# A change to a kernel

A Trainium2 kernel in raw Bass. Each change is traced through the code before it is run; then its result is given, and at the end why.

## The inputs

From the reference program:

~~~python
D_MODEL = 1024
BATCH = 1
SEQ = 1024
DEPTH = 1
DEC_BATCH = 1
DEC_SEQ = 512
PAST_LEN = 128
D_FF = 2816
N_HEADS_A = 8
N_KV_A = 2
HEAD_DIM_A = 64
GROUP_A = N_HEADS_A // N_KV_A
WINDOW = 128
BLOCK = 128
N_HEADS_B = 8
Q_LORA = 256
KV_LORA = 128
NOPE_B = 64
ROPE_B = 32
QK_DIM_B = NOPE_B + ROPE_B
V_DIM_B = 64
ROPE_THETA = 10000.0
EPS = 1e-6
A_Q = N_HEADS_A * HEAD_DIM_A
A_KV = N_KV_A * HEAD_DIM_A
IN_WIDTH = A_Q + 2 * A_KV + Q_LORA + KV_LORA + ROPE_B
MIX_WIDTH = N_HEADS_A * HEAD_DIM_A + N_HEADS_B * V_DIM_B
N_MOD = 9
kernel_name = "hymba_swa_mla_macaron_adaln_encoder"
_drawn_inputs = setup_inputs
def setup_inputs(seed: int = 0) -> dict:
    key = jax.random.key(seed)
    ks = jax.random.split(key, 32)
    f32 = jnp.float32
    def nrm(k, shape, std):
        return jax.random.normal(k, shape, f32) * std
    def gain(k, dim):
        return 1.0 + 0.02 * jax.random.normal(k, (DEPTH, dim), f32)
    L = DEPTH
    return {
        "x_prompt": nrm(ks[0], (BATCH, SEQ, D_MODEL), 1.0),
        "x_sample": nrm(ks[1], (DEC_BATCH, DEC_SEQ, D_MODEL), 1.0),
        "c_prompt": nrm(ks[2], (BATCH, D_MODEL), 1.0),
        "c_sample": nrm(ks[3], (DEC_BATCH, D_MODEL), 1.0),
        "ada_w": nrm(ks[4], (L, D_MODEL, N_MOD * D_MODEL), D_MODEL ** -0.5),
        "ada_b": nrm(ks[5], (L, N_MOD * D_MODEL), 0.02),
        "ffn1_norm": gain(ks[6], D_MODEL),
        "ffn1_wg": nrm(ks[7], (L, D_MODEL, D_FF), D_MODEL ** -0.5),
        "ffn1_wu": nrm(ks[8], (L, D_MODEL, D_FF), D_MODEL ** -0.5),
        "ffn1_wd": nrm(ks[9], (L, D_FF, D_MODEL), D_FF ** -0.5),
        "mix_norm": gain(ks[10], D_MODEL),
        "w_in": nrm(ks[11], (L, D_MODEL, IN_WIDTH), D_MODEL ** -0.5),
        "swa_q_norm": gain(ks[12], HEAD_DIM_A),
        "swa_k_norm": gain(ks[13], HEAD_DIM_A),
        "swa_sink": nrm(ks[14], (L, N_HEADS_A), 0.5),
        "mla_q_lora_norm": gain(ks[15], Q_LORA),
        "mla_w_uq": nrm(ks[16], (L, Q_LORA, N_HEADS_B * QK_DIM_B), Q_LORA ** -0.5),
        "mla_kv_lora_norm": gain(ks[17], KV_LORA),
        "mla_w_ukv": nrm(ks[18], (L, KV_LORA, N_HEADS_B * (NOPE_B + V_DIM_B)), KV_LORA ** -0.5),
        "mla_q_norm": gain(ks[19], QK_DIM_B),
        "mla_k_norm": gain(ks[20], QK_DIM_B),
        "w_out": nrm(ks[21], (L, MIX_WIDTH, D_MODEL), MIX_WIDTH ** -0.5),
        "ffn2_norm": gain(ks[22], D_MODEL),
        "ffn2_wg": nrm(ks[23], (L, D_MODEL, D_FF), D_MODEL ** -0.5),
        "ffn2_wu": nrm(ks[24], (L, D_MODEL, D_FF), D_MODEL ** -0.5),
        "ffn2_wd": nrm(ks[25], (L, D_FF, D_MODEL), D_FF ** -0.5),
        "final_norm": gain(ks[26], D_MODEL),
    }
def setup_inputs(seed=0):
    import zlib
    import numpy as np
    out = dict(_drawn_inputs(seed))
    spreads = {}
    factors = {'ffn1_norm': 6.682,
     'mix_norm': 8.0,
     'swa_q_norm': 8.0,
     'swa_k_norm': 8.0,
     'swa_sink': 8.0,
     'mla_q_lora_norm': 8.0,
     'mla_kv_lora_norm': 8.0,
     'mla_q_norm': 8.0,
     'mla_k_norm': 8.0,
     'ffn2_norm': 7.522,
     'final_norm': 2.823}
    for name, (base, spread) in spreads.items():
        noise = np.random.default_rng([zlib.crc32(name.encode()), seed]).standard_normal(out[name].shape)
        drawn = base * np.exp(spread * noise) if base else spread * noise
        out[name] = __import__('jax').numpy.asarray(drawn.astype(out[name].dtype))
    for name, factor in factors.items():
        out[name] = (out[name] * factor).astype(out[name].dtype)
    return out
~~~

## The kernel

This version passes the check below. Parts that the changes do not touch are left out, as marked.

~~~python
from contextlib import ExitStack
import concourse.bass as bass
import numpy as np
from concourse import mybir
F32 = mybir.dt.float32
F32R = mybir.dt.float32r
BF16 = mybir.dt.bfloat16
ALU = mybir.AluOpType
ACT = mybir.ActivationFunctionType
AX_X = mybir.AxisListType.X
P = 128
D = 1024
KD = D // P
S_PROMPT, S_SAMPLE = 1024, 512
TOK = S_PROMPT + S_SAMPLE
CH = 512
NCH = TOK // CH
NT = TOK // P
TPC = CH // P
F = 2816
FT = F // P
# ... lines 22 to 24 left out
HA, KVA, DA = 8, 2, 64
HB, NOPE, ROPE, VB = 8, 64, 32, 64
QKB = NOPE + ROPE
# ... lines 28 to 32 left out
ROW_KVL = ROW_QL + QL // P
ROW_QN = ROW_KVL + 1
# ... lines 35 to 41 stand in the diff
ADA_PER = (NJ - ADA_FIRST) // ADA_ITS
ADA_AT = (1, 3, 4, 7, 8, 9)
def build(nc, io):
    with ExitStack() as ctx:
        def sem(name):
            return ctx.enter_context(nc.semaphore(name))
        def sb(scope, name, shape, dt=F32):
            return scope.enter_context(nc.sbuf_tensor(name, shape, dt))
        PS = ctx.enter_context(nc.psum_tensor("PS", [P, 8, 512], F32))
        ident = sb(ctx, "ident", [P, P])
        ones = sb(ctx, "ones", [P, P])
        eps_col = sb(ctx, "eps_col", [P, 3])
        par = sb(ctx, "par", [P, NROW])
        mod = sb(ctx, "mod", [P, NJ, NCH])
# ... lines 56 to 61 stand in the diff
                if offset:
                    e.enter_context(nc.sbuf_tensor(f"pad_{items[0][0]}", [P, offset // 4], F32))
                return [e.enter_context(nc.sbuf_tensor(name, shape, dt)) for name, shape, dt in items]
        HW = 2 * KD * TOK * 4
# ... lines 66 to 89 left out
        sA = ExitStack()
# ... lines 91 to 98 stand in the diff
        sH.close()
        sS = ExitStack()
        sb(sS, "o_swa_hi", [P, KD // 2, TOK], F32R)
# ... lines 102 to 108 stand in the diff
        mbuf, esink, rden, mask, ident16, sink = placed(HW + 58560, [
            ("mbuf", [P, MR, QKB + 8], F32), ("esink", [P, MR, 4], F32), ("rden", [P, 2, 4], F32),
            ("mask", [P, 2, P], BF16), ("ident16", [P, P], BF16), ("sink", [P, HA], F32)])
        uq_hi, uq_lo, ukv_hi, ukv_lo, win_hi, win_lo = placed(0, [
            ("uq_hi", [P, 2, HB * QKB], F32R), ("uq_lo", [P, 2, HB * QKB], F32R),
            ("ukv_hi", [P, HB * (NOPE + VB)], F32R), ("ukv_lo", [P, HB * (NOPE + VB)], F32R),
            ("win_hi", [P, KD, W_IN], F32R), ("win_lo", [P, KD, W_IN], F32R)])
# ... lines 116 to 128 left out
        hn, qT_st, ht_hi, kT_st = placed(HW, [
            ("hn", [P, KD, P], F32), ("qT_st", [QKB, 2, HB, P], F32R), ("ht_hi", [P, KD, P], F32R),
            ("kT_st", [QKB, 2, HB, P], F32R)])
        rstd_m, gw_a, gw_b, rope_in, ropeb_in, tab_a, tab_bk, tab_bq, cT_hi, cT_lo = placed(HW + 24576, [
            ("rstd_m", [P, TOK], F32), ("gw_a", [P, 2, 2, DA], F32), ("gw_b", [P, 2, 2, ROPE], F32),
# ... lines 134 to 144 stand in the diff
        scr_sw = nc.dram_tensor("scr_sw", (NT, P, 2, 5 * P), F32, kind="Internal").ap()
# ... lines 146 to 152 stand in the diff
        mix_pieces += [(w_in[k * P:(k + 1) * P, :], win_in[:, k, :], win_hi[:, k, :], win_lo[:, k, :]) for k in range(KD)]
        N_MW = len(mix_pieces)
# ... lines 155 to 184 left out
        sq_used = sem("sq_used")
# ... lines 186 to 199 left out
        acc_done = sem("acc_done")
        ffn_done = sem("ffn_done")
        out_done = sem("out_done")
        class Steps:
            made = []
            def __init__(self, owner, name, *steps):
                self.sem, self.steps, self.owner, self.i = sem(name), steps, owner, 0
                Steps.made.append(self)
            def at(self, tile, step):
                return tile * len(self.steps) + (4 * len(self.steps) + self.steps.index(step) + 1)
            def tick(self, step):
                assert self.steps[self.i % len(self.steps)] == step, (step, self.i)
                self.i += 1
                return self.sem, 1
        def start_counts(eng, owner):
            for s in Steps.made:
                if s.owner == owner:
                    eng.sem_inc(s.sem, 4 * len(s.steps))
# ... lines 218 to 225 left out
        aM = Steps("act", "act_mla", "q_copied", "v_copied", "k_square", "q_root", "k_root")
        aT = Steps("act", "act_mla_T", "qT", "kT")
        aS = Steps("act", "act_swa_T", "swT")
# ... lines 229 to 235 stand in the diff
        gM = Steps("pool", "pool_mla", "table")
# ... lines 237 to 240 left out
        scores_done, exps_done, pv_done = sem("scores_done"), sem("exps_done"), sem("pv_done")
        acc_kept, out_back = sem("acc_kept"), sem("out_back")
        den_chain, rden_ready, o_scaled = sem("den_chain"), sem("rden_ready"), sem("o_scaled")
        o_turned, o_hi_done, o_lo_done = sem("o_turned"), sem("o_hi_done"), sem("o_lo_done")
        att_set, ones_rows = sem("att_set"), sem("ones_rows")
        mw_landed = [sem(f"mw_landed{i}") for i in range(N_MW)]
        mw_hi_ready, mw_ready = sem("mw_hi_ready"), sem("mw_ready")
        rope_landed, ropeb_landed, gains_landed = sem("rope_landed"), sem("ropeb_landed"), sem("gains_landed")
        ones_set = sem("ones_set")
        va_written, sw_written, vb_written = sem("va_written"), sem("sw_written"), sem("vb_written")
        mq_written, mk_written = sem("mq_written"), sem("mk_written")
        att_consts, swa_landed = sem("att_consts"), sem("swa_landed")
        k_landed, v_landed = [sem(f"k_landed{i}") for i in range(6)], [sem(f"v_landed{i}") for i in range(2)]
# ... lines 254 to 259 stand in the diff
        y_root, y_rstd, fgain_landed = sem("y_root"), sem("y_rstd"), sem("fgain_landed")
        y_written = [sem(f"y_written{i}") for i in range(YR)]
        block = ctx.enter_context(nc.Block())
        RS, WS, DS = 2, 3, 2
        NPAIR = FT // 2
# ... lines 265 to 514 left out
        NPP = KD // 2
# ... lines 516 to 788 left out
        def tok(u):
            return bass.ds(u * P, P)
# ... lines 791 to 813 left out
            pe.wait_ge(vM.sem, vM.at(u, "k_rope"))
# ... lines 815 to 880 left out
        def act_l(act, u):
            act.wait_ge(pL.sem, pL.at(u, "latent_T"))
            act.wait_ge(pM.sem, pM.at(u - 1, "kv"))
# ... lines 884 to 887 left out
        def act_m(act, u):
# ... lines 889 to 892 left out
            act.activation(q2, PS[:, 6:8, 0:384], ACT.Copy)
            act.activation(s2_, PS[:, 6:8, 0:384], ACT.Square).then_inc(*aM.tick("q_copied"))
# ... lines 895 to 901 stand in the diff
            act.activation(m_sq[:, :, 0:NOPE], kv[:, :, 0:NOPE], ACT.Square).then_inc(*aM.tick("k_square"))
            act.activation(st[:, 16:24], st[:, 16:24], ACT.Sqrt, bias=eps_col[:, 2:3]).then_inc(*aM.tick("q_root"))
        def act_k_root(act, u):
            act.wait_ge(vM.sem, vM.at(u, "k_sum"))
            act.activation(st[:, 24:32], st[:, 24:32], ACT.Sqrt, bias=eps_col[:, 0:1], scale=1.0 / QKB) \
               .then_inc(*aM.tick("k_root"))
        def act_t(act, u):
            act.wait_ge(pT_.sem, pT_.at(u, "qT"))
            act.wait_ge(mq_written, (u - 1) * 32 + 64)
            act.activation(qT_st[:, 0, :, :].rearrange("p (b h) t -> p b (h t)", b=2), PS[0:QKB, 4:6, :], ACT.Copy,
                           scale=par[0:QKB, ROW_QN:ROW_QN + 1]).then_inc(*aT.tick("qT"))
            act.wait_ge(pT_.sem, pT_.at(u, "kT"))
            act.wait_ge(mk_written, (u - 1) * 32 + 64)
            act.activation(kT_st[:, 0, :, :].rearrange("p (b h) t -> p b (h t)", b=2), PS[0:QKB, 6:8, :], ACT.Copy,
                           scale=par[0:QKB, ROW_KN:ROW_KN + 1]).then_inc(*aT.tick("kT"))
# ... lines 917 to 952 left out
            dve.wait_ge(vZ.sem, vZ.at(u, "rot2"))
# ... lines 954 to 956 left out
            dve.wait_ge(vZ.sem, vZ.at(u, "rot1"))
# ... lines 958 to 969 left out
        def dve_m(dve, u):
            dve.wait_ge(aM.sem, aM.at(u, "q_copied"))
            dve.tensor_reduce(st[:, 16:24], m_sq[:, :, :], AX_X, ALU.add).then_inc(*vM.tick("q_sum"))
            qr, m_t = qb_sb[:, :, NOPE:QKB], m_sq[:, :, NOPE:QKB]
            hd = ROPE // 2
            dve.wait_ge(vM.sem, vM.at(u, "q_sum"))
# ... lines 976 to 979 left out
            i.then_inc(*vM.tick("rot2"))
            dve.wait_ge(vM.sem, vM.at(u, "rot2"))
            dve.tensor_tensor(qr, qr, tab_bq[:, 0:1, :].to_broadcast([P, HB, ROPE]), ALU.mult).then_inc(*vM.tick("rot1"))
            dve.wait_ge(vM.sem, vM.at(u, "rot1"))
            dve.tensor_tensor(qr, qr, m_t, ALU.add).then_inc(*vM.tick("q_rope"))
        def dve_m_norm(dve, u):
            dve.wait_ge(aM.sem, aM.at(u, "q_root"))
            dve.reciprocal(st[:, 16:24], st[:, 16:24]).then_inc(*vM.tick("q_rstd"))
# ... lines 988 to 993 stand in the diff
            dve.tensor_scalar(st[:, 24:32], st[:, 24:32], krs[:, bass.ds(u, 1)], None, ALU.add) \
               .then_inc(*vM.tick("k_sum"))
        def dve_k(dve, u):
            dve.wait_ge(aM.sem, aM.at(u, "k_root"))
            dve.reciprocal(st[:, 24:32], st[:, 24:32]).then_inc(*vM.tick("k_rstd"))
            dve.wait_ge(vM.sem, vM.at(u, "k_rstd"))
            dve.wait_ge(gZ.sem, gZ.at(u, "kr2"))
            dve.wait_ge(pT_.sem, pT_.at(u - 1, "kT"))
            kv = PS[:, 4:6, :].rearrange("p b (h c) -> p (b h) c", c=NOPE + VB)
            rk = st[:, 24:32].unsqueeze(2)
            dve.tensor_tensor(kb_sb[:, :, 0:NOPE], kv[:, :, 0:NOPE], rk.to_broadcast([P, HB, NOPE]), ALU.mult)
            dve.tensor_tensor(kb_sb[:, :, NOPE:QKB], krr[:, bass.ds(u, 1), :].to_broadcast([P, HB, ROPE]),
                              rk.to_broadcast([P, HB, ROPE]), ALU.mult).then_inc(*vM.tick("k_rope"))
        def dve_t(dve, u):
            for i, (name, lo, st_, row, written) in enumerate((("qT", "q_lo", qT_st, ROW_QN, mq_written),
# ... lines 1009 to 1011 left out
                dve.scalar_tensor_tensor(out=st_[:, 1, :, :].rearrange("p (b h) t -> p b (h t)", b=2),
                                         in0=PS[0:QKB, 4 + 2 * i:6 + 2 * i, :], scalar=par[0:QKB, row:row + 1],
                                         in1=hi.bitcast(F32), op0=ALU.mult, op1=ALU.subtract).then_inc(*vT.tick(lo))
        def pool_x(pool, u):
            static = isinstance(u, int)
            pool.wait_ge(rstd_ready, NCH + u // TPC + 1 if static else 2 * NCH)
            if not (static and u == 0):
                pool.wait_ge(gN.sem, gN.at(u - 1, "h_lo"))
                pool.wait_ge(aN.sem, aN.at(u - 1, "h_hi"))
            pool.tensor_tensor(hn[:, :, :], XT[:, :, tok(u)], rstd_m[:, None, tok(u)].to_broadcast([P, KD, P]), ALU.mult) \
# ... lines 1022 to 1029 stand in the diff
            pool.wait_ge(aN.sem, aN.at(u, "h_hi"))
            pool.tensor_tensor(ht_lo[:, :, :], hn[:, :, :], ht_hi[:, :, :].bitcast(F32), ALU.subtract) \
                .then_inc(*gN.tick("h_lo"))
        def pool_z(pool, u):
            pool.wait_ge(rope_landed, u * 16 + 16)
            pool.wait_ge(vZ.sem, vZ.at(u - 1, "rot1"))
            pool.tensor_tensor(tab_a[:, :, :, :].rearrange("p s v d -> p s (v d)"), gw_a[:, :, :, :].rearrange("p s v d -> p s (v d)"),
                               rope_in[:, 0:2 * DA].unsqueeze(1).to_broadcast([P, 2, 2 * DA]), ALU.mult)
            pool.tensor_tensor(tab_bk[:, :, :].rearrange("p v d -> p (v d)"), gw_b[:, 1, :, :].rearrange("p v d -> p (v d)"),
                               rope_in[:, 2 * DA:], ALU.mult).then_inc(*gZ.tick("tables"))
# ... lines 1040 to 1052 left out
        def pool_m(pool, u):
            pool.wait_ge(ropeb_landed, u * 16 + 16)
            pool.wait_ge(vM.sem, vM.at(u - 1, "rot1"))
            pool.tensor_tensor(tab_bq[:, :, :].rearrange("p v d -> p (v d)"), gw_b[:, 0, :, :].rearrange("p v d -> p (v d)"),
                               ropeb_in[:, :], ALU.mult).then_inc(*gM.tick("table"))
        def sp_z(sp, u):
            sp.wait_ge(aZ.sem, aZ.at(u, "z_copied"))
            sp.dma_start(scr_va[bass.ds(u, 1)].rearrange("a p c -> p (a c)"), z_sb[:, 640:768]).then_inc(va_written, 16)
        def sp_rope(sp, u):
            sp.wait_ge(gZ.sem, gZ.at(u - 1, "tables"))
            sp.dma_start(rope_in[:, :], io["rope"][bass.ds(u, 1)].rearrange("a p d -> p (a d)")).then_inc(rope_landed, 16)
        def sp_ropeb(sp, u):
# ... lines 1065 to 1067 left out
        def sp_s(sp, u):
            sp.wait_ge(vS.sem, vS.at(u, "sw_lo"))
            sp.dma_start(scr_sw[bass.ds(u, 1)].rearrange("a p i c -> p (a i c)"),
# ... lines 1071 to 1084 stand in the diff
        def turns(eng, plan, done=()):
            lags = [lag for _, lag in plan]
            lo, hi = max(lags), NT + min(lags)
            for u in range(min(lags), lo):
                for stage, lag in plan:
                    if 0 <= u - lag < NT and (stage, u - lag) not in done:
                        stage(eng, u - lag)
            with eng.Fori(lo, hi) as u:
                for stage, lag in plan:
                    stage(eng, u - lag)
            for u in range(hi, NT + max(lags)):
                for stage, lag in plan:
                    if 0 <= u - lag < NT:
                        stage(eng, u - lag)
        def mix_pe(pe):
            pe.wait_ge(mw_ready, N_MW)
# ... lines 1101 to 1112 left out
        def mix_dma(sp):
            sp.wait_ge(w_ready, PER_FFN + RS)
            gain = {"a": (DA, ("swa_q_norm", "swa_k_norm"), gw_a, 0), "b": (ROPE, ("mla_q_norm", "mla_k_norm"), gw_b, NOPE)}
            for d, names, dst, c0 in gain.values():
                for s, name in enumerate(names):
                    g, hd = io[name][0, :], d // 2
# ... lines 1119 to 1125 stand in the diff
                self.u, self.kind, self.tile0, self.keys = u, kind, tile0, keys
                self.head, self.group, self.part, self.seq = head, group, part, seq
                self.nk = len(keys)
# ... lines 1129 to 1133 left out
                self.q, self.q_sem = (q_swa, q_swa_landed) if self.swa else (q_ring, q_landed)
        units = []
        seqs = ((0, S_PROMPT // P), (S_PROMPT // P, S_SAMPLE // P))
        for first, n in seqs:
            for tile in range(first, first + n):
                for g in range(KVA):
                    keys = [k for k in (tile - 1, tile, tile + 1) if first <= k < first + n]
                    units.append(Unit(len(units), "swa", tile, keys, group=g))
        N_SWA = len(units)
        for seq, (first, n) in enumerate(seqs):
# ... lines 1144 to 1146 left out
        NU = len(units)
        steps = [(un, t) for un in units for t in range(un.nk)]
        first_step, maxes_before = {}, {}
        for un in units:
            first_step[un.u] = sum(v.nk for v in units[:un.u])
            maxes_before[un.u] = sum(v.pieces for v in units[:un.u])
# ... lines 1153 to 1158 stand in the diff
            return head % 2 if seq == 0 else 2 + head % 4
        def k_cols(seq, head):
            n = (S_PROMPT, S_SAMPLE)[seq]
# ... lines 1162 to 1164 left out
        def q_count(u):
# ... lines 1166 to 1178 stand in the diff
                    c = (2 * piece + j) * P
# ... lines 1180 to 1204 left out
        def pe_scores(pe, un, t):
            i = first_step[un.u] + t
            if i >= 2:
                pe.wait_ge(exps_done, i - 1)
            out, key = PS[:, 2 + i % 2, :], un.keys[t]
            if t == 0:
                pe.wait_ge(m_row, un.u + 1)
            if un.swa:
                g = un.group
                pe.matmul(out, swa_ka[:, key, g, :], un.q[:, un.slot, 0, :], start=True, stop=False)
                mm = pe.matmul(out, swa_kb[0:DA + 1, key, g, :], un.q[0:DA + 1, un.slot, 1, :], start=False, stop=True)
                if key != un.tile0:
                    mm = pe.matmul(out.rearrange("p (h q) -> p h q", h=4), ident16[:, :],
                                   mask[:, int(key < un.tile0):int(key < un.tile0) + 1, :].to_broadcast([P, 4, P]),
                                   start=False, stop=True, skip_group_check=True)
            else:
                c = k_cols(un.seq, un.head) + t * P
                pe.matmul(out, k_hi[0:QKB + 1, c:c + P], un.q[0:QKB + 1, un.slot, 0, :], start=True, stop=False)
                pe.matmul(out, k_hi[0:QKB, c:c + P], un.q[0:QKB, un.slot, 1, :], start=False, stop=False)
                mm = pe.matmul(out, k_lo[0:QKB, c:c + P], un.q[0:QKB, un.slot, 0, :], start=False, stop=True)
# ... lines 1225 to 1240 stand in the diff
                pe.wait_ge(o_scaled, un.u)
            for q in range(4):
                mm = pe.transpose(PS[:, 5, q * VW:(q + 1) * VW], acc[0:VW, un.rd, q * P:(q + 1) * P], ident[0:VW, 0:VW])
            mm.then_inc(out_back, 1)
# ... lines 1245 to 1248 left out
        def pe_turn(pe, un):
            if un.u in turn_no:
                k, c0 = turn_no[un.u], o_cols(un)
                pe.wait_ge(o_scaled, un.u + 1)
                if k >= 1:
                    pe.wait_ge(o_lo_done, k)
                for i in range(2 if un.swa else 4):
                    mm = pe.transpose(PS[:, 7, i * P:(i + 1) * P], o_sb[:, c0 + i * P:c0 + (i + 1) * P], ident[:, :])
                mm.then_inc(o_turned, 1)
# ... lines 1258 to 1289 stand in the diff
            act.activation(un.q[r:r + 1, un.slot, which, :], PS[r:r + 1, 6, :], ACT.Copy, scale=-1.0).then_inc(m_row, 1)
        def act_sink(act, un):
            if un.swa:
                act.wait_ge(m_placed, un.u + 1)
                act.activation(esink[:, un.m_slot, :], esink[:, un.m_slot, :], ACT.Exp).then_inc(sink_exp, 1)
# ... lines 1295 to 1303 stand in the diff
                    PS[:, 7, 0:2 * P].rearrange("p (j c) -> p j c", j=2)
            return h[:, 4 + un.head // 2, un.tile0 * P:(un.tile0 + TPC) * P], PS[:, 7, :]
        def act_turn(act, un):
            if un.u in turn_no:
                act.wait_ge(o_turned, turn_no[un.u] + 1)
                dst, src = o_place(H_hi, un)
                act.activation(dst, src, ACT.Copy).then_inc(o_hi_done, 1)
        def act_acc(act, un):
            act.wait_ge(pv_done, last_step[un.u] + 1)
            if un.u >= 2:
                act.wait_ge(out_back, un.u - 1)
            act.activation(acc[0:VW, un.rd, :], PS[0:VW, 4, :], ACT.Copy).then_inc(acc_kept, 1)
        def attention_act(act):
            for un in units[0:2]:
                act_sink(act, un)
# ... lines 1319 to 1337 stand in the diff
            if un.u >= MR:
                dve.wait_ge(m_turned, un.u - MR + 1)
            m = mbuf[:, un.m_slot, QKB:QKB + 4]
            if not un.swa:
                dve.tensor_reduce(m[:, piece:piece + 1], PS[:, 0:un.nk // 4, :].rearrange("p b c -> p (b c)"), AX_X,
                                  ALU.max).then_inc(reds_done, 1)
                return
            dve.tensor_reduce(m[:, 2 * piece:2 * piece + 2], PS[:, 0:2, 0:un.nk * P], AX_X, ALU.max).then_inc(reds_done, 1)
            if piece == 1:
                m = m.rearrange("p (e j) -> p e j", e=2)
                sk = sink[:, 4 * un.group:4 * un.group + 4].rearrange("p (j e) -> p e j", e=2)
                dve.wait_ge(reds_done, a + 1)
                dve.tensor_tensor(m.bitcast(F32R), m, sk, ALU.max).then_inc(pair_chain, 1)
                dve.wait_ge(pair_chain, un.u + 1)
                dve.tensor_tensor(esink[:, un.m_slot, :].rearrange("p (e j) -> p e j", e=2), sk, m, ALU.subtract) \
                   .then_inc(m_placed, 1)
        def dve_scale(dve, un):
            dve.wait_ge(out_back, un.u + 1)
            out = PS[:, 5, 0:4 * VW].rearrange("p (q c) -> p q c", q=4)
            den = rden[:, un.rd, :]
            if un.swa:
                dve.wait_ge(sink_exp, un.u + 1)
                dve.tensor_tensor(den.unsqueeze(2), out[:, :, DA:DA + 1], esink[:, un.m_slot, :].unsqueeze(2), ALU.add) \
                   .then_inc(den_chain, 1)
                dve.wait_ge(den_chain, un.u + 1)
                dve.reciprocal(den, den).then_inc(rden_ready, 1)
            else:
                dve.reciprocal(den.unsqueeze(2), out[:, :, VB:VB + 1]).then_inc(rden_ready, 1)
            dve.wait_ge(rden_ready, un.u + 1)
            if un.u >= 2:
                dve.wait_ge(o_turned, turns_until(un.u - 2))
            c0 = o_cols(un)
            if un.swa:
                o = o_sb[:, c0:c0 + 2 * P].rearrange("p (j e d) -> p e j d", j=2, e=2)
                v = out.rearrange("p (e j) c -> p e j c", e=2)[:, :, :, 0:DA]
                by = den.rearrange("p (e j) -> p e j", e=2).unsqueeze(3).to_broadcast([P, 2, 2, DA])
            else:
                o = o_sb[:, c0:c0 + CH].rearrange("p (q e d) -> p q e d", q=4, e=2)[:, :, un.e, :]
# ... lines 1376 to 1381 stand in the diff
                hi, _ = o_place(H_hi, un)
                dve.tensor_tensor(dst, src, hi.bitcast(F32), ALU.subtract).then_inc(o_lo_done, 1)
        def attention_dve(dve):
            dve.wait_ge(att_set, 3)
            dve.wait_ge(att_consts, 32)
# ... lines 1387 to 1413 stand in the diff
            pool.memset(k_hi[QKB:QKB + 1, :].bitcast(F32), 1.0).then_inc(k_rows, 1)
            pool.wait_ge(k_rows, 1)
            pool.wait_ge(att_consts, 32)
# ... lines 1417 to 1422 stand in the diff
                hi = scr_sw[t0:t1, rows_, 0, 4 * P:5 * P].rearrange("t p c -> p t c")
                lo = scr_sw[t0:t1, rows_, 1, 4 * P:5 * P].rearrange("t p c -> p t c")
# ... lines 1425 to 1438 stand in the diff
        def load_q(sp, un):
            if un.u >= QR and units[un.u - QR].swa == un.swa:
                sp.wait_ge(scores_done, last_step[un.u - QR] + 1)
# ... lines 1442 to 1452 left out
        def attention_loads(sp):
# ... lines 1454 to 1458 left out
            def load_k(seq, head):
                first, n = seqs[seq]
                if seq == 0 and head >= 2:
                    sp.wait_ge(scores_done, last_step[unit_of(0, head - 2, 1).u] + 1)
                if seq == 1 and head < 4:
                    sp.wait_ge(scores_done, last_step[unit_of(0, 6 + head // 2, 1).u] + 1)
                if seq == 1 and head >= 4:
                    sp.wait_ge(scores_done, last_step[unit_of(1, head - 4, 0).u] + 1)
                c, slot = k_cols(seq, head), k_slot(seq, head)
                for dst, i in ((k_hi, 0), (k_lo, 1)):
                    sp.dma_start(dst[0:QKB, c:c + n * P].bitcast(F32),
                                 scr_kb[i, :, head, first * P:(first + n) * P]).then_inc(k_landed[slot], 16)
            def load_v(seq, pair):
                first, n = seqs[seq]
                job = seq * (HB // 2) + pair
# ... lines 1474 to 1481 stand in the diff
                    load_q(sp, units[un.u + QR])
                if un.u == 2 * QR:
                    sp.wait_ge(mq_written, 32 * (NT + 1))
                    sp.wait_ge(mk_written, 32 * (NT + 1))
                    sp.wait_ge(vb_written, 16 * (NT + 1))
                    sp.wait_ge(ones_rows, 2)
                    load_k(0, 0)
                    load_k(0, 1)
                    load_v(0, 0)
# ... lines 1491 to 1504 left out
        def wo_loads(sp):
            wo = io["w_out"][0].rearrange("(k p) n -> p k n", p=P)
            sp.wait_ge(scores_done, len(steps))
            for i in range(NCH * KD):
                m = i % KD
                if i >= RS:
# ... lines 1511 to 1516 stand in the diff
                act.wait_ge(wo_done, i - WS + 1)
            act.activation(W_hi[:, i % WS, :], raw[:, i % RS, :], ACT.Copy).then_inc(wo_hi, 1)
# ... lines 1519 to 1573 left out
        def wo_dve(dve):
            for i in range(NCH * KD):
# ... lines 1576 to 1579 left out
                if c > 0 and m == 5:
                    apply_dve(dve, 1, c - 1, (3, 6))
# ... lines 1582 to 1587 stand in the diff
            pair_up(dve, 2, NCH - 1, 1)
# ... lines 1589 to 1592 left out
        def y_turn(pe, t):
            pe.wait_ge(acc_done, DS + (2 * NPAIR - 1) * NCH * KD + (t // TPC + 1) * KD)
# ... lines 1595 to 1721 left out
~~~

## The check

Each version is built for the chip and then run in the instruction-level simulator with its race detector on. The run must end, and the outputs must be finite and agree with the reference within bounds. A version can fail by a data race, a semaphore race, a deadlock, NaN or inf, wrong values, a read of memory that it has not written, or a refusal by the build. The simulator fills memory that was never written with NaN and refuses most reads of bytes that still belong to an earlier tile.

## Change 1, to the kernel above

~~~diff
--- before.py
+++ after.py
@@ -35,7 +35,10 @@
 ROW_KN = ROW_QN + 1
 ROW_C = ROW_KN + 1
 NROW = ROW_C + 2 * KD
-QR, PR, MR = 4, 3, 5
+QR, MR = 4, 6
+ER, HR = 3, 4
+PV_LAG = 3
+VHL = 2 * VB + 2
 AR = 3
 ADA_FIRST = 3 * KD
 ADA_ITS = 8
@@ -56,6 +59,8 @@
         by_block = mod[:, :, :].rearrange("p (b r k) c -> p b r k c", b=3, r=3)
         hscale, hgate = by_block[:, :, 1, :, :], by_block[:, :, 2, :, :]
         silu_c = sb(ctx, "silu_c", [P, KD, 2])
+        with ExitStack() as sX:
+            XT_r = sb(sX, "XT_r", [P, KD, TOK], F32R)
         XT = sb(ctx, "XT", [P, KD, TOK])
         def placed(offset, items):
             with ExitStack() as e:
@@ -91,8 +96,7 @@
         q_ring = sb(sA, "q_ring", [P, QR, 2, CH], F32R)
         k_hi = sb(sA, "k_hi", [P, 2 * S_PROMPT], F32R)
         k_lo = sb(sA, "k_lo", [P, 2 * S_PROMPT], F32R)
-        vv = sb(sA, "vv", [P, 2, S_PROMPT // P, 2, VB + 2])
-        probs = sb(sA, "probs", [P, PR, CH])
+        vv = sb(sA, "vv", [P, 2, S_PROMPT // P, 2, VHL], F32R)
         acc = sb(sA, "acc", [P, 2, CH])
         o_sb = sb(sA, "o_sb", [P, 2 * CH])
         sA.close()
@@ -102,7 +106,7 @@
         swa_ka = sb(sS, "swa_ka", [P, NT, KVA, P], F32R)
         swa_kb = sb(sS, "swa_kb", [P, NT, KVA, P], F32R)
         sb(sS, "o_swa_lo", [P, KD // 2, TOK], F32R)
-        swa_v = sb(sS, "swa_v", [P, NT, KVA, DA + 2])
+        swa_v = sb(sS, "swa_v", [P, NT, KVA, DA + 2], F32R)
         q_swa = sb(sS, "q_swa", [P, QR, 2, CH], F32R)
         sS.close()
         mask3, = placed(HW + 24576, [("mask3", [P, 3, P], F32)])
@@ -134,11 +138,22 @@
             ("rope_in", [P, 2 * DA + 2 * ROPE], F32), ("ropeb_in", [P, 2 * ROPE], F32),
             ("tab_a", [P, 2, 2, DA], F32), ("tab_bk", [P, 2, ROPE], F32), ("tab_bq", [P, 2, ROPE], F32),
             ("cT_hi", [P, 3, P], F32R), ("cT_lo", [P, 3, P], F32R)])
-        z_sb, z_sq, sw_hl, qb_sb, kb_sb, vb_sb, ht_lo = placed(HW + 37888, [
+        z_sb, z_sq, sw_hl, qb_sb, kb_sb = placed(HW + 37888, [
             ("z_sb", [P, W_IN], F32), ("z_sq", [P, 5 * P], F32), ("sw_hl", [P, 2, 5 * P], F32R),
-            ("qb_sb", [P, HB, QKB], F32), ("kb_sb", [P, HB, QKB], F32), ("vb_sb", [P, HB, VB + 2], F32),
-            ("ht_lo", [P, KD, P], F32R)])
+            ("qb_sb", [P, HB, QKB], F32), ("kb_sb", [P, HB, QKB], F32)])
+        ht_lo, = placed(HW + 58560, [("ht_lo", [P, KD, P], F32R)])
         m_sq = kb_sb
+        vb_hl, = placed(58368, [("vb_hl", [P, HB, VHL], F32R)])
+        def spare(k, i, at=XT_r):
+            return at[:, k, CH + i * CH:CH + (i + 1) * CH]
+        def e_slot(i):
+            return spare(4 + i % ER // 2, i % ER % 2, XT)
+        def p_hi(i):
+            return spare(i % HR // 2, i % 2)
+        def p_lo(i):
+            return spare(2 + i % HR // 2, i % 2)
+        def swa_raw(t0, t1, g, at=XT):
+            return at[:, 6 + g, CH + t0 * DA:CH + t1 * DA].rearrange("p (t c) -> p t c", c=DA)
         x_sqm, = placed(HW + 37888, [("x_sqm", [P, 2, 2, TOK], F32)])
         x_sqw = placed(HW, [("x_sqw0", [P, 2, CH], F32)]) + placed(HW + 12288, [("x_sqw1", [P, 2, CH], F32)])
         x_sqa, = placed(HW + 34816, [("x_sqa", [P, CH], F32)])
@@ -146,7 +161,8 @@
         scr_va = nc.dram_tensor("scr_va", (NT, P, KVA * DA), F32, kind="Internal").ap()
         scr_qb = nc.dram_tensor("scr_qb", (2, QKB, HB, TOK), F32, kind="Internal").ap()
         scr_kb = nc.dram_tensor("scr_kb", (2, QKB, HB, TOK), F32, kind="Internal").ap()
-        scr_vb = nc.dram_tensor("scr_vb", (NT, P, HB * (VB + 2)), F32, kind="Internal").ap()
+        scr_vb = nc.dram_tensor("scr_vb", (NT, P, HB * VHL), F32, kind="Internal").ap()
+        scr_xt = nc.dram_tensor("scr_xt", (NT, P, KD, P), F32, kind="Internal").ap()
         w_in, w_uq, w_ukv = io["w_in"][0], io["mla_w_uq"][0], io["mla_w_ukv"][0]
         mix_pieces = [(w_uq.rearrange("(k p) c -> p k c", p=P), uq_in[:, :, :], uq_hi[:, :, :], uq_lo[:, :, :]),
                       (w_ukv, ukv_in[:, :], ukv_hi[:, :], ukv_lo[:, :])]
@@ -229,7 +245,7 @@
         vS = Steps("dve", "dve_swa_T", "sw_lo")
         vZ = Steps("dve", "dve_proj", "c_rstd", "ckv", "sums", "qk_rstd", "qk_normed", "rot2", "rot1", "qk")
         vL = Steps("dve", "dve_latent", "cT_lo")
-        vM = Steps("dve", "dve_mla", "q_sum", "rot2", "rot1", "q_rope", "q_rstd", "q_normed", "k_red", "k_sum", "k_rstd", "k_rope")
+        vM = Steps("dve", "dve_mla", "q_sum", "rot2", "rot1", "q_rope", "q_rstd", "q_normed", "v_lo", "k_red", "k_sum", "k_rstd", "k_rope")
         vT = Steps("dve", "dve_mla_T", "q_lo", "k_lo")
         gN = Steps("pool", "pool_norm", "x", "h_lo")
         gZ = Steps("pool", "pool_proj", "tables", "kr1", "kr2")
@@ -254,6 +270,9 @@
         q_landed = [sem(f"q_landed{i}") for i in range(QR)]
         q_swa_landed = [sem(f"q_swa_landed{i}") for i in range(QR)]
         swa_last, k_rows = sem("swa_last"), sem("k_rows")
+        xt_kept, xt_back = sem("xt_kept"), sem("xt_back")
+        swa_v_landed, swa_v_hi, swa_v_ready = sem("swa_v_landed"), sem("swa_v_hi"), sem("swa_v_ready")
+        p_hi_done, p_lo_done = sem("p_hi_done"), sem("p_lo_done")
         wo_landed = [sem(f"wo_landed{i}") for i in range(2)]
         wo_hi, wo_ready, wo_done, wo_added = sem("wo_hi"), sem("wo_ready"), sem("wo_done"), sem("wo_added")
         y_turned, y_scaled, y_summed = sem("y_turned"), sem("y_scaled"), sem("y_summed")
@@ -895,7 +914,7 @@
             act.wait_ge(pM.sem, pM.at(u, "kv"))
             act.wait_ge(vb_written, (u - 1) * 16 + 32)
             kv = PS[:, 4:6, :].rearrange("p b (h c) -> p (b h) c", c=NOPE + VB)
-            act.activation(vb_sb[:, :, 0:VB], kv[:, :, NOPE:NOPE + VB], ACT.Copy).then_inc(*aM.tick("v_copied"))
+            act.activation(vb_hl[:, :, 0:VB], kv[:, :, NOPE:NOPE + VB], ACT.Copy).then_inc(*aM.tick("v_copied"))
         def act_m_roots(act, u):
             kv = PS[:, 4:6, :].rearrange("p b (h c) -> p (b h) c", c=NOPE + VB)
             act.wait_ge(vM.sem, vM.at(u, "q_sum"))
@@ -988,6 +1007,10 @@
             dve.wait_ge(vM.sem, vM.at(u, "q_rstd"))
             dve.tensor_tensor(qb_sb[:, :, :], qb_sb[:, :, :], st[:, 16:24].unsqueeze(2).to_broadcast([P, HB, QKB]), ALU.mult) \
                .then_inc(*vM.tick("q_normed"))
+            kv = PS[:, 4:6, :].rearrange("p b (h c) -> p (b h) c", c=NOPE + VB)
+            dve.wait_ge(aM.sem, aM.at(u, "v_copied"))
+            dve.tensor_tensor(vb_hl[:, :, VB + 2:VHL], kv[:, :, NOPE:NOPE + VB], vb_hl[:, :, 0:VB].bitcast(F32),
+                              ALU.subtract).then_inc(*vM.tick("v_lo"))
             dve.wait_ge(aM.sem, aM.at(u, "k_square"))
             dve.tensor_reduce(st[:, 24:32], m_sq[:, :, 0:NOPE], AX_X, ALU.add).then_inc(*vM.tick("k_red"))
             dve.wait_ge(vM.sem, vM.at(u, "k_red"))
@@ -1022,8 +1045,8 @@
                 .then_inc(*gN.tick("x"))
         def pool_ones(pool, u):
             if isinstance(u, int) and u == 0:
-                pool.wait_ge(sq_used, 2 * NCH * NPP + 2)
-                pool.memset(vb_sb[:, :, VB:VB + 2], 1.0).then_inc(ones_set, 1)
+                pool.wait_ge(mw_ready, N_MW)
+                pool.memset(vb_hl[:, :, VB:VB + 2].bitcast(F32), 1.0).then_inc(ones_set, 1)
         def pool_n(pool, u):
             if isinstance(u, int) and u == 0:
                 pool.wait_ge(ffn_steps, down_step(0, NPAIR - 1, NCH * KD - 1))
@@ -1071,14 +1094,19 @@
                          sw_hl[:, :, :].rearrange("p i c -> p (i c)").bitcast(F32)).then_inc(sw_written, 16)
         def sp_m(sp, u):
             sp.wait_ge(ones_set, 1)
-            sp.wait_ge(aM.sem, aM.at(u, "v_copied"))
-            sp.dma_start(scr_vb[bass.ds(u, 1)].rearrange("a p c -> p (a c)"), vb_sb[:, :, :].rearrange("p h d -> p (h d)")) \
+            sp.wait_ge(vM.sem, vM.at(u, "v_lo"))
+            sp.dma_start(scr_vb[bass.ds(u, 1)].rearrange("a p c -> p (a c)"),
+                         vb_hl[:, :, :].rearrange("p h d -> p (h d)").bitcast(F32)) \
               .then_inc(vb_written, 16)
         def sp_t(sp, u):
             for st_, scr, lo, written in ((qT_st, scr_qb, "q_lo", mq_written), (kT_st, scr_kb, "k_lo", mk_written)):
                 sp.wait_ge(vT.sem, vT.at(u, lo))
                 for i in range(2):
                     sp.dma_start(scr[i, :, :, tok(u)], st_[:, i, :, :].bitcast(F32)).then_inc(written, 16)
+        def sp_keep(sp, u):
+            if isinstance(u, int) and u == 0:
+                sp.wait_ge(acc_done, DS + NPAIR * NCH * KD)
+            sp.dma_start(scr_xt[bass.ds(u, 1)].rearrange("a p k c -> p (a k) c"), XT[:, :, tok(u)]).then_inc(xt_kept, 16)
         def sp_swa(sp, u):
             if isinstance(u, int) and u == NT - 1:
                 swa_loads(sp)
@@ -1119,7 +1147,7 @@
                     sp.dma_start(dst[:, s, 0, :], g[c0:c0 + d].partition_broadcast(P)).then_inc(gains_landed, 16)
                     sp.dma_start(dst[:, s, 1, 0:hd], g[c0 + hd:c0 + d].partition_broadcast(P)).then_inc(gains_landed, 16)
                     sp.dma_start(dst[:, s, 1, hd:d], g[c0:c0 + hd].partition_broadcast(P)).then_inc(gains_landed, 16)
-            turns(sp, [(sp_rope, 0), (sp_ropeb, 1), (sp_swa, 1), (sp_m, 2), (sp_t, 2), (sp_s, 1), (sp_z, 0)])
+            turns(sp, [(sp_rope, 0), (sp_ropeb, 1), (sp_swa, 1), (sp_m, 2), (sp_t, 2), (sp_s, 1), (sp_z, 0), (sp_keep, 0)])
         VW = DA + 2
         class Unit:
             def __init__(self, u, kind, tile0, keys, head=0, group=0, part=0, seq=0):
@@ -1153,6 +1181,9 @@
         last_step = {un.u: first_step[un.u] + un.nk - 1 for un in units}
         turns_out = [un for un in units if un.swa or un.e == 1]
         turn_no = {un.u: i for i, un in enumerate(turns_out)}
+        def done_at(u):
+            return last_step[u] + 2 * PV_LAG
+        N_ALL = len(steps) + 11
         def turns_until(u):
             return sum(1 for un in turns_out if un.u <= u)
         def k_slot(seq, head):
@@ -1166,13 +1197,19 @@
             return sum(48 if v.swa else 16 for v in units[:u + 1] if v.slot == u % QR and v.swa == units[u].swa)
         def v_job(un):
             return un.seq * (HB // 2) + un.head // 2
+        def maxes_at(i):
+            if i >= len(steps) or steps[i][0].u + 2 >= NU:
+                return []
+            (un, t), ahead = steps[i], units[steps[i][0].u + 2]
+            return [(ahead, piece) for piece in range(ahead.pieces)
+                    if t == (piece + 4 if un.nk == 8 else min(piece, un.nk - 1))]
         def pe_max(pe, un, piece):
             a = maxes_before[un.u] + piece
             if a >= 1:
                 pe.wait_ge(reds_done, a)
             pe.wait_ge(un.q_sem[un.slot], q_count(un.u))
             if un.swa and NT - 1 in un.keys:
-                pe.wait_ge(swa_last, 16 * 8)
+                pe.wait_ge(swa_last, 16 * 6)
             if un.swa:
                 k0, n, g = un.keys[0], un.nk, un.group
                 for j in range(2):
@@ -1225,16 +1262,21 @@
             mm.then_inc(scores_done, 1)
         def pe_values(pe, un, t):
             i = first_step[un.u] + t
-            pe.wait_ge(exps_done, i + 1)
-            if t == 0 and un.u >= 1:
-                pe.wait_ge(acc_kept, un.u)
+            pe.wait_ge(p_lo_done, i + 1)
             if un.swa:
-                v = swa_v[:, un.keys[t], un.group, :]
+                key = un.keys[t]
+                pe.wait_ge(swa_v_ready, 1 + int(key == NT - 1))
+                v_hi, v_lo = swa_v[:, key, un.group, :], swa_raw(key, key + 1, un.group, XT_r)[:, 0, :]
             else:
                 job = v_job(un)
                 pe.wait_ge(v_landed[job % 2], 16 * (job // 2 + 1))
-                v = vv[:, job % 2, t, un.e, :]
-            pe.matmul(PS[0:VW, 4, :], v, probs[:, i % PR, :], start=(t == 0), stop=(t == un.nk - 1)).then_inc(pv_done, 1)
+                v_hi, v_lo = vv[:, job % 2, t, un.e, 0:VW], vv[:, job % 2, t, un.e, VW:VHL]
+            first, last = t == 0, t == un.nk - 1
+            if first and un.u >= 1:
+                pe.wait_ge(acc_kept, un.u)
+            pe.matmul(PS[0:VW, 4, :], v_hi, p_hi(i), start=first, stop=False)
+            pe.matmul(PS[0:VB, 4, :], v_lo, p_hi(i), start=False, stop=False)
+            pe.matmul(PS[0:VW, 4, :], v_hi, p_lo(i), start=False, stop=last).then_inc(pv_done, 1)
         def pe_back(pe, un):
             pe.wait_ge(acc_kept, un.u + 1)
             if un.u >= 1:
@@ -1258,32 +1300,27 @@
         def attention_pe(pe):
             pe.wait_ge(att_set, 3)
             pe.wait_ge(ones_rows, 2)
-            pe.wait_ge(swa_landed, 16 * 8)
+            pe.wait_ge(swa_landed, 16 * 6)
             for un in units[0:2]:
                 for piece in range(un.pieces):
                     pe_max(pe, un, piece)
             pe_max_turn(pe, units[0])
-            for i, (un, t) in enumerate(steps):
-                pe_scores(pe, un, t)
-                if t == 0 and un.u >= 2:
-                    pe_back(pe, units[un.u - 2])
-                if t == 0 and un.u + 1 < NU:
+            for i in range(N_ALL):
+                if i < len(steps):
+                    un, t = steps[i]
+                    pe_scores(pe, un, t)
+                for v in units:
+                    if i == done_at(v.u):
+                        pe_back(pe, v)
+                if i < len(steps) and t == 0 and un.u + 1 < NU:
                     pe_max_turn(pe, units[un.u + 1])
-                if i >= 2:
-                    pe_values(pe, *steps[i - 2])
-                if t == 1 and un.u >= 3:
-                    pe_turn(pe, units[un.u - 3])
-                if un.u + 2 < NU:
-                    ahead = units[un.u + 2]
-                    for piece in range(ahead.pieces):
-                        if t == (piece + 4 if un.nk == 8 else min(piece, un.nk - 1)):
-                            pe_max(pe, ahead, piece)
-            for un, t in steps[-2:]:
-                pe_values(pe, un, t)
-            for un in units[-2:]:
-                pe_back(pe, un)
-            for un in units[-3:]:
-                pe_turn(pe, un)
+                if PV_LAG <= i < len(steps) + PV_LAG:
+                    pe_values(pe, *steps[i - PV_LAG])
+                for v in units:
+                    if i == done_at(v.u) + 2:
+                        pe_turn(pe, v)
+                for ahead, piece in maxes_at(i):
+                    pe_max(pe, ahead, piece)
         def act_max_row(act, un):
             act.wait_ge(m_turned, un.u + 1)
             r, which = (DA, 1) if un.swa else (QKB, 0)
@@ -1295,9 +1332,14 @@
         def act_exp(act, un, t):
             i = first_step[un.u] + t
             act.wait_ge(scores_done, i + 1)
-            if i >= PR:
-                act.wait_ge(pv_done, i - PR + 1)
-            act.activation(probs[:, i % PR, :], PS[:, 2 + i % 2, :], ACT.Exp).then_inc(exps_done, 1)
+            if i >= ER:
+                act.wait_ge(p_lo_done, i - ER + 1)
+            act.activation(e_slot(i), PS[:, 2 + i % 2, :], ACT.Exp).then_inc(exps_done, 1)
+        def act_p_hi(act, i):
+            act.wait_ge(exps_done, i + 1)
+            if i >= HR:
+                act.wait_ge(pv_done, i - HR + 1)
+            act.activation(p_hi(i), e_slot(i), ACT.Copy).then_inc(p_hi_done, 1)
         def o_place(h, un):
             if un.swa:
                 return h[:, 2 * un.group:2 * un.group + 2, un.tile0 * P:(un.tile0 + 1) * P], \
@@ -1319,19 +1361,21 @@
             act_max_row(act, units[0])
             act.wait_ge(va_written, 16 * (NT + 1))
             act.wait_ge(sw_written, 16 * (NT + 1))
-            for un, t in steps:
-                act_exp(act, un, t)
-                if t == 0 and un.u + 1 < NU:
-                    act_max_row(act, units[un.u + 1])
-                if t == 1 and un.u >= 1:
-                    act_acc(act, units[un.u - 1])
-                if t == 1 and un.u >= 3:
-                    act_turn(act, units[un.u - 3])
-                if t == un.nk - 1 and un.u + 2 < NU:
-                    act_sink(act, units[un.u + 2])
-            act_acc(act, units[-1])
-            for un in units[-3:]:
-                act_turn(act, un)
+            for i in range(N_ALL):
+                for v in units:
+                    if i == last_step[v.u] + PV_LAG + 1:
+                        act_acc(act, v)
+                if i < len(steps):
+                    un, t = steps[i]
+                    act_exp(act, un, t)
+                    if t == 0 and un.u + 1 < NU:
+                        act_max_row(act, units[un.u + 1])
+                    act_p_hi(act, i)
+                    if t == un.nk - 1 and un.u + 2 < NU:
+                        act_sink(act, units[un.u + 2])
+                for v in units:
+                    if i == done_at(v.u) + 3:
+                        act_turn(act, v)
         def dve_max(dve, un, piece):
             a = maxes_before[un.u] + piece
             dve.wait_ge(maxes_done, a + 1)
@@ -1376,6 +1420,8 @@
                 v, by = out[:, :, 0:VB], den.unsqueeze(2).to_broadcast([P, 4, VB])
             dve.tensor_tensor(o, v, by, ALU.mult).then_inc(o_scaled, 1)
         def dve_turn(dve, un):
+            if un.u == 0:
+                dve.wait_ge(vb_written, 16 * (NT + 1))
             if un.u in turn_no:
                 dve.wait_ge(o_hi_done, turn_no[un.u] + 1)
                 dst, src = o_place(H_lo, un)
@@ -1387,27 +1433,20 @@
             for un in units[0:2]:
                 for piece in range(un.pieces):
                     dve_max(dve, un, piece)
-            for un in units:
-                ahead = units[un.u + 2].pieces if un.u + 2 < NU else 0
-                if un.swa:
-                    for piece in range(ahead):
-                        dve_max(dve, units[un.u + 2], piece)
-                if un.u >= 2:
-                    dve_scale(dve, units[un.u - 2])
-                if un.u >= 3:
-                    dve_turn(dve, units[un.u - 3])
-                if not un.swa:
-                    for piece in range(ahead):
-                        dve_max(dve, units[un.u + 2], piece)
-            for un in units[-2:]:
-                dve_scale(dve, un)
-            for un in units[-3:]:
-                dve_turn(dve, un)
+            for i in range(N_ALL):
+                for v in units:
+                    if i == done_at(v.u):
+                        dve_scale(dve, v)
+                for v in units:
+                    if i == done_at(v.u) + 4:
+                        dve_turn(dve, v)
+                for ahead, piece in maxes_at(i):
+                    dve_max(dve, ahead, piece)
         def attention_pool(pool):
             pool.wait_ge(pZ.sem, pZ.at(NT - 1, "z"))
             pool.memset(mbuf[:, :, :], 0.0).then_inc(att_set, 1)
             pool.wait_ge(att_set, 1)
-            pool.memset(swa_v[:, :, :, DA:VW], 1.0).then_inc(att_set, 1)
+            pool.memset(swa_v[:, :, :, DA:VW].bitcast(F32), 1.0).then_inc(att_set, 1)
             pool.wait_ge(att_set, 2)
             pool.memset(swa_kb[DA:DA + 1, :, :, :].rearrange("p t g c -> p (t g c)").bitcast(F32), 1.0).then_inc(att_set, 1)
             pool.wait_ge(att_set, 3)
@@ -1417,6 +1456,25 @@
             pool.tensor_copy(ident16[:, :], ident[:, :]).then_inc(ones_rows, 1)
             pool.wait_ge(ones_rows, 1)
             pool.tensor_copy(mask[:, :, :], mask3[:, 0:2, :]).then_inc(ones_rows, 1)
+            swa_v_split(pool, 0, NT - 1)
+            for i, (un, t) in enumerate(steps):
+                if un.swa and un.tile0 == NT - 2 and un.group == 0 and t == 0:
+                    swa_v_split(pool, NT - 1, NT)
+                pool.wait_ge(p_hi_done, i + 1)
+                if i >= HR:
+                    pool.wait_ge(pv_done, i - HR + 1)
+                pool.tensor_tensor(p_lo(i), e_slot(i), p_hi(i).bitcast(F32), ALU.subtract).then_inc(p_lo_done, 1)
+        def swa_v_split(pool, t0, t1):
+            no = int(t0 > 0)
+            pool.wait_ge(swa_v_landed, 32 * (no + 1))
+            for g in range(KVA):
+                i = pool.tensor_copy(swa_v[:, t0:t1, g, 0:DA], swa_raw(t0, t1, g))
+            i.then_inc(swa_v_hi, 1)
+            pool.wait_ge(swa_v_hi, no + 1)
+            for g in range(KVA):
+                raw_ = swa_raw(t0, t1, g)
+                i = pool.tensor_tensor(swa_raw(t0, t1, g, XT_r), raw_, swa_v[:, t0:t1, g, 0:DA].bitcast(F32), ALU.subtract)
+            i.then_inc(swa_v_ready, 1)
         def swa_tiles(sp, t0, t1, landed):
             for g in range(KVA):
                 rows_ = slice(g * DA, (g + 1) * DA)
@@ -1425,14 +1483,15 @@
                 sp.dma_start(swa_ka[0:DA, t0:t1, g, :].bitcast(F32), hi).then_inc(landed, 16)
                 sp.dma_start(swa_ka[DA:P, t0:t1, g, :].bitcast(F32), lo).then_inc(landed, 16)
                 sp.dma_start(swa_kb[0:DA, t0:t1, g, :].bitcast(F32), hi).then_inc(landed, 16)
-                sp.dma_start(swa_v[:, t0:t1, g, 0:DA], scr_va[t0:t1, :, g * DA:(g + 1) * DA].rearrange("t p c -> p t c")) \
-                  .then_inc(landed, 16)
+                sp.dma_start(swa_raw(t0, t1, g), scr_va[t0:t1, :, g * DA:(g + 1) * DA].rearrange("t p c -> p t c")) \
+                  .then_inc(swa_v_landed, 16)
         def swa_loads(sp):
             sp.wait_ge(pZ.sem, pZ.at(NT - 1, "z"))
             sp.wait_ge(va_written, 16 * NT)
             sp.wait_ge(sw_written, 16 * NT)
             sp.dma_start(sink[:, :], io["swa_sink"][0, :].partition_broadcast(P)).then_inc(att_consts, 16)
             sp.dma_start(mask3[:, :, :], io["mask"]).then_inc(att_consts, 16)
+            sp.wait_ge(xt_kept, 16 * NT)
             swa_tiles(sp, 0, NT - 1, swa_landed)
             for un in units[0:QR]:
                 load_q(sp, un)
@@ -1474,8 +1533,8 @@
                 if job >= 2:
                     before = (seq, pair - 2) if pair >= 2 else (0, pair + 2)
                     sp.wait_ge(pv_done, last_step[unit_of(before[0], 2 * before[1] + 1, seqs[before[0]][1] // TPC - 1).u] + 1)
-                sp.dma_start(vv[:, job % 2, 0:n, :, :].rearrange("p t e c -> p t (e c)"),
-                             scr_vb[first:first + n, :, pair * 2 * VW:(pair + 1) * 2 * VW]
+                sp.dma_start(vv[:, job % 2, 0:n, :, :].rearrange("p t e c -> p t (e c)").bitcast(F32),
+                             scr_vb[first:first + n, :, pair * 2 * VHL:(pair + 1) * 2 * VHL]
                              .rearrange("t p c -> p t c")).then_inc(v_landed[job % 2], 16)
             for un in units:
                 if un.u + QR < NU:
@@ -1511,6 +1570,11 @@
                     sp.wait_ge(wo_ready, i - RS + 1)
                 sp.dma_start(raw[:, i % RS, :].rearrange("p (k m) -> p k m", k=KD), wo[:, :, m * P:(m + 1) * P]) \
                   .then_inc(wo_landed[i % RS], 16)
+                if 1 <= i <= KD:
+                    if i == 1:
+                        sp.wait_ge(pv_done, len(steps))
+                    sp.dma_start(XT[:, i - 1, CH:TOK].rearrange("p (t c) -> p t c", c=P),
+                                 scr_xt[TPC:NT, :, i - 1, :].rearrange("t p c -> p t c")).then_inc(xt_back, 16)
         def wo_split_hi(act, i):
             act.wait_ge(wo_landed[i % RS], 16 * (i // RS + 1))
             if i >= WS:
@@ -1582,6 +1646,8 @@
                 if c > 0 and m == 6:
                     apply_dve(dve, 1, c - 1, (6, KD + 1))
                 dve.wait_ge(wo_done, i + 1)
+                if c == 1:
+                    dve.wait_ge(xt_back, 16 * (m + 1))
                 xt = XT[:, m, c * CH:(c + 1) * CH]
                 dve.scalar_tensor_tensor(out=xt, in0=PS[:, i % WOB, :], scalar=hgate[:, 1, m, c:c + 1], in1=xt,
                                          op0=ALU.mult, op1=ALU.add).then_inc(wo_added, 1)
~~~

### Trace

1. Hunks in order.
   - Constants: `MR` 5→6; `PR` goes; `ER`=3, `HR`=4, `PV_LAG`=3, `VHL`=130.
   - `XT_r` (F32R) is allocated and released before `XT`, so it shares XT's bytes.
   - `vv` and `swa_v` become F32R, `probs` goes.
   - `vb_hl` is placed at 58368, `ht_lo` at HW+58560; `spare`, `e_slot`, `p_hi`, `p_lo`, `swa_raw` cut XT columns 512 to 1535.
   - DRAM `scr_vb` widens; `scr_xt` is new.
   - `vM` gains "v_lo". New semaphores: `xt_kept`, `xt_back`, `swa_v_landed`, `swa_v_hi`, `swa_v_ready`, `p_hi_done`, `p_lo_done`.
   - `pool_ones` changes its wait; `sp_m` waits "v_lo"; `sp_keep` is new.
   - PE, ACT and DVE attention loops are re-lagged; PV is three matmuls into bank 4; Pool makes `p_lo` and the V split.
   - `swa_tiles` counts V loads on `swa_v_landed`; `wo_loads` restores XT; `wo_dve` waits `xt_back`.

2. XT carving. `e_slot` uses rows k=4,4,5; `p_hi` k=0,1; `p_lo` k=2,3; `swa_raw` k=6,7, columns 512 to 512+12·64=1280. These are disjoint and below 1536. Chunk 0 of XT is untouched.

3. Saving XT. `sp_keep` at u=0 waits `acc_done` ≥ DS+NPAIR·NCH·KD. `y_turn` counts FFN 2 to DS+2·NPAIR·NCH·KD on the last chunk, so the first value is the end of FFN 1. All 12 saves are issued by turn 11; `swa_loads` runs at turn 12 and waits `xt_kept` 16·12, the full total. The V loads follow that wait, and Pool's, ACT's and later users follow the V loads or later waits. Closed by `sp.wait_ge(xt_kept, 16 * NT)`.

4. `mbuf` grows to 6·104·4=2496 bytes; with its neighbours 3424, inside the 4096 of `ht_lo` at the same offset. Sum for `ht_lo`: 37888+4736+2560+5120+3072+3072+2112=58560, its old place. `mbuf` is set after `pZ.at(NT - 1, "z")`, so that overlay closes.

5. `vb_hl` at 58368 for 8·130·4=4160 bytes. In `placed(0, ...)`: 2·6144+2·4096=20480, `win_hi` 8·1184·4=37888, so `win_lo` begins exactly at 58368. Does `vb_hl` damage live weights? The memset waits `mw_ready` N_MW, hence after the writes of `win_lo`, but nothing printed in `pool_ones` or `act_m` waits for its last reader. The projection matmuls are left out, so whether `win_lo` is read there cannot be read from the printed lines. If it is, this is a race in the mixer. Left open as a serious possibility; the explicit wait on `mw_ready` shows the overlay was chosen.

6. `vb_hl` contents. ACT writes 0:64, Pool 64:66, DVE 66:130 = source minus the rounded part. DVE waits `v_copied`; ACT's next write waits `vb_written`, which follows the store after "v_lo". DVE's "v_lo" therefore also follows the earlier store. `kv` in banks 4 and 5 is held until "k_rope", later on the same engine. `vM` order: q_normed, v_lo, k_red matches. `dve_turn` for unit 0 waits all `vb_written` before writing `H_lo` over those bytes. Closed.

7. Probability chain at i=0: scores, `act_exp` writes `e_slot(0)`, `act_p_hi` waits `exps_done` 1, Pool waits `p_hi_done` 1 and writes `p_lo(0)`, PE at i=3 waits `p_lo_done` 1. At i=3 ACT waits `p_lo_done` 1 before reusing `e_slot(0)`, so Pool has read it. At i=4 `p_hi` waits `pv_done` 1, issued by PE at loop 3 after scores 3; scores 4 waits `exps_done` 3. No cycle. Pool operands are all in SBUF.

8. Accumulator. Unit 0 with two keys: last_step 1, values at loop 4, `act_acc` at loop 5 ahead of `act_exp(5)`. PE at loop 5 begins unit 1 and waits `acc_kept` 1; `act_acc` depends on `pv_done` 2 only. `done_at(0)`=7: `pe_back` after scores 7. `dve_scale` follows at 7, `pe_turn` at 9, `act_turn` at 10, `dve_turn` at 11. The last unit: done_at = len+5, +4 = len+9 < N_ALL = len+11. Loops drain. `v_lo` has 64 columns into PS[0:64]; the first matmul had start over 66 rows, so the accumulation is sound.

9. Maxes reach units two ahead at the same step on PE and DVE through `maxes_at`. DVE scale precedes max at one i, PE back precedes max too, so orders agree. The mbuf slots of 6 cover the longer lag of `esink` readers: unit u+2 reaches slot reuse only after several short units. Is it tight? SWA units have 2 or 3 steps; `dve_scale` for u is at last_step+6, up to three units later, and max for u+6 is issued in unit u+4. Closed by 6.

10. V load count. `swa_tiles(sp, 0, NT - 1, ...)` adds two DMAs of 16 to `swa_v_landed`, and the one-tile call adds two more to the same semaphore. Pool waits `32 * (no + 1)`, that is 32, then 64. Can the later two help meet 32? The K loads keep separate `swa_landed` and `swa_last`; the V loads lost that separation. The call for the last tile is in a left-out line, so a wait between the batches cannot be confirmed or excluded. Suspicion kept.

11. XT restore. In `wo_loads`, i=1..8 each issue one DMA with `.then_inc(xt_back, 16)`; the only added wait is `pv_done` at i=1. DVE for c=1 waits `xt_back` ≥ 16·(m+1): 16 at m=0, 128 at m=7. Can 16 be met by a DMA other than row 0's? At c=1, m=0, DVE needs `wo_done` 9, so `raw` i=8 has been loaded. Pieces up to i=7, with their `XT` restores, were issued before that load; restore 7 comes directly after. Seven restores are thus issued, none waited on individually. `wo_ready` orders the `raw` loads. The Trainium skill's DMA page says that two DMAs in flight sharing a semaphore can satisfy the earlier count with the later one's engine completions, and that completion is not FIFO per issuing engine. The final wait of 128 is exact; whether the seven before it are sound is left open.

12. Does anything else order row m? DVE's `scalar_tensor_tensor` on `xt` has only `wo_done` and `xt_back`. `wo_done` comes from matmuls on `H` and weights. Whether either closes row m is left open; chunk 2 is covered by the wait of 128.

13. Ranking. The fully printed suspicion is `xt_back`: intermediate counts that unordered increments may meet. `swa_v_landed` has the same shape and would be met earlier if its batches are unordered. The `win_lo` overlay would give a data race first if the left-out projection reads it. The forecast is a semaphore race, with a data race as the main alternative.

Verdict before the run: it fails with a semaphore race (chance of passing: 20 in 100).

### Result

The version failed with a data race.

~~~text
RaceCondition: Single-core race (core 0)
WRITE(vb_hl) without proper synchronization with prior op READ(win_lo) which is PE instruction #5041, but this WRITE is only synchronized with PE instructions through #5037.
Prior Instruction I-3332 :  PE Matmult out=[dt.float32@PS_set:[[4096, 128], [1, 512]]] in=[dt.float32r@win_lo_set:[[9472, 128], [1, 512]], dt.float32r@ht_hi_set:[[1024, 128], [1, 128]]] start_tensor_calc=False stop_tensor_calc=False tile_size=(128, 128) tile_position=(0, 0) 
Current Instruction I-15550 :  PL Memset wait:S[mw_ready]>=10 out=[dt.float32@vb_hl_set+64:[[1040, 128], [130, 8], [1, 2]]] mode=Const constant=1065353216  update:S[ones_set]++1
~~~

## Why change 1 failed

Another version passed the same check. Against the failing version:

~~~diff
--- before.py
+++ after.py
@@ -143,7 +143,7 @@
             ("qb_sb", [P, HB, QKB], F32), ("kb_sb", [P, HB, QKB], F32)])
         ht_lo, = placed(HW + 58560, [("ht_lo", [P, KD, P], F32R)])
         m_sq = kb_sb
-        vb_hl, = placed(58368, [("vb_hl", [P, HB, VHL], F32R)])
+        vb_hl, vb_out = XT_r[:, :, 0:VHL], XT_r[:, :, 0:VHL].bitcast(F32)
         def spare(k, i, at=XT_r):
             return at[:, k, CH + i * CH:CH + (i + 1) * CH]
         def e_slot(i):
@@ -270,7 +270,7 @@
         q_landed = [sem(f"q_landed{i}") for i in range(QR)]
         q_swa_landed = [sem(f"q_swa_landed{i}") for i in range(QR)]
         swa_last, k_rows = sem("swa_last"), sem("k_rows")
-        xt_kept, xt_back = sem("xt_kept"), sem("xt_back")
+        xt_kept, xt_front, xt_back = sem("xt_kept"), sem("xt_front"), sem("xt_back")
         swa_v_landed, swa_v_hi, swa_v_ready = sem("swa_v_landed"), sem("swa_v_hi"), sem("swa_v_ready")
         p_hi_done, p_lo_done = sem("p_hi_done"), sem("p_lo_done")
         wo_landed = [sem(f"wo_landed{i}") for i in range(2)]
@@ -914,6 +914,7 @@
             act.wait_ge(pM.sem, pM.at(u, "kv"))
             act.wait_ge(vb_written, (u - 1) * 16 + 32)
             kv = PS[:, 4:6, :].rearrange("p b (h c) -> p (b h) c", c=NOPE + VB)
+            act.wait_ge(xt_kept, 32)
             act.activation(vb_hl[:, :, 0:VB], kv[:, :, NOPE:NOPE + VB], ACT.Copy).then_inc(*aM.tick("v_copied"))
         def act_m_roots(act, u):
             kv = PS[:, 4:6, :].rearrange("p b (h c) -> p (b h) c", c=NOPE + VB)
@@ -1044,9 +1045,9 @@
             pool.tensor_tensor(hn[:, :, :], XT[:, :, tok(u)], rstd_m[:, None, tok(u)].to_broadcast([P, KD, P]), ALU.mult) \
                 .then_inc(*gN.tick("x"))
         def pool_ones(pool, u):
-            if isinstance(u, int) and u == 0:
-                pool.wait_ge(mw_ready, N_MW)
-                pool.memset(vb_hl[:, :, VB:VB + 2].bitcast(F32), 1.0).then_inc(ones_set, 1)
+            if isinstance(u, int) and u == 1:
+                pool.wait_ge(xt_kept, 16)
+                pool.memset(vb_out[:, :, VB:VB + 2], 1.0).then_inc(ones_set, 1)
         def pool_n(pool, u):
             if isinstance(u, int) and u == 0:
                 pool.wait_ge(ffn_steps, down_step(0, NPAIR - 1, NCH * KD - 1))
@@ -1095,8 +1096,7 @@
         def sp_m(sp, u):
             sp.wait_ge(ones_set, 1)
             sp.wait_ge(vM.sem, vM.at(u, "v_lo"))
-            sp.dma_start(scr_vb[bass.ds(u, 1)].rearrange("a p c -> p (a c)"),
-                         vb_hl[:, :, :].rearrange("p h d -> p (h d)").bitcast(F32)) \
+            sp.dma_start(scr_vb[bass.ds(u, 1)].rearrange("a p (h d) -> (a p) h d", d=VHL), vb_out) \
               .then_inc(vb_written, 16)
         def sp_t(sp, u):
             for st_, scr, lo, written in ((qT_st, scr_qb, "q_lo", mq_written), (kT_st, scr_kb, "k_lo", mk_written)):
@@ -1106,6 +1106,8 @@
         def sp_keep(sp, u):
             if isinstance(u, int) and u == 0:
                 sp.wait_ge(acc_done, DS + NPAIR * NCH * KD)
+            else:
+                sp.wait_ge(xt_kept, u * 16)
             sp.dma_start(scr_xt[bass.ds(u, 1)].rearrange("a p k c -> p (a k) c"), XT[:, :, tok(u)]).then_inc(xt_kept, 16)
         def sp_swa(sp, u):
             if isinstance(u, int) and u == NT - 1:
@@ -1543,6 +1545,8 @@
                     sp.wait_ge(mq_written, 32 * (NT + 1))
                     sp.wait_ge(mk_written, 32 * (NT + 1))
                     sp.wait_ge(vb_written, 16 * (NT + 1))
+                    for t in range(2):
+                        sp.dma_start(XT[:, :, tok(t)], scr_xt[t]).then_inc(xt_front, 16)
                     sp.wait_ge(ones_rows, 2)
                     load_k(0, 0)
                     load_k(0, 1)
@@ -1646,6 +1650,8 @@
                 if c > 0 and m == 6:
                     apply_dve(dve, 1, c - 1, (6, KD + 1))
                 dve.wait_ge(wo_done, i + 1)
+                if i == 0:
+                    dve.wait_ge(xt_front, 32)
                 if c == 1:
                     dve.wait_ge(xt_back, 16 * (m + 1))
                 xt = XT[:, m, c * CH:(c + 1) * CH]
~~~

The message names a Pool memset of `vb_hl` against a PE read of `win_lo`. In `placed(0, ...)`, `uq` and `ukv` take 2·6144 + 2·4096 = 20480 bytes and `win_hi` takes 37888. So `win_lo` begins at 58368, exactly where `vb_hl` was placed. The 4160 bytes lie inside row k=0 of `win_lo` (1184·4 = 4736). The memset hits elements 64, 65, 194, 195 and so on; the matmul reads the first 512.

`pool.wait_ge(mw_ready, N_MW)` orders the memset after the weights are split. PE starts on the same count, so the wait orders no PE read of those weights, and #5041 is uncovered. The deciding rule, from the message, is that a write must be ordered after earlier reads of its bytes.

A later wait on one read would not cure it: the weights stay live across tiles, while ACT and DVE rewrite `vb_hl` for every tile.

The repair cures it. `vb_hl` moves to `XT_r[:, :, 0:VHL]`, columns of token tiles 0 and 1. `xt_kept` waits of 16 and 32, made meaningful by the serial wait in `sp_keep`, protect those columns. They are reloaded on `xt_front`.

A chip would be harmed (not run): the code overwrites weights in use, and the Trainium skill's architecture page calls unsynchronised access a real hazard.

The trace in hindsight. Step 5 computed the exact overlap and then stopped, treating the life of `win_lo` as unknowable. The projection itself is left out, but printed lines point to the answer. `mix_pe` opens with `pe.wait_ge(mw_ready, N_MW)`, the very count that frees the memset. `mix_pieces` splits `w_in` into `win_hi` and `win_lo`. `turns` runs the mixer stages tile by tile, with `ht_hi` and `ht_lo` made anew for each tile. Weights that are split before PE starts are there to be read for every tile.

Step 6 then closed `vb_hl` on its own producers, its store and `H_lo`, without `win_lo`, although its ACT and DVE writes damage the same weights.

Step 13 put a late suspected semaphore hazard above this earlier one, though it rightly named the overlay as the data race alternative.

The `xt_back` counting of step 11 and the `swa_v_landed` counting of step 10 stay in the passing version, and the check accepted both. For `xt_back`, the Trainium skill's DMA page still describes in-flight DMAs filling each other's counts; harm there was not run.

To carry over. When a change places a buffer at a fixed offset over another, add up the offsets and find the last reader of the old bytes: a wait that only says the old data is ready also releases its readers and protects none of them.
